# A change to a kernel

A Trainium2 kernel in Tile. Each change is traced through the code before it is run; then its result is given, and at the end why.

## The inputs

From the reference program:

~~~python
D_MODEL = 1024
BATCH = 1
SEQ = 256
DEPTH = 1
D_MIX = D_MODEL
D_CONV = D_MIX // 2
CONV_GROUPS = 8
D_GLA = D_MIX - D_CONV
GLA_HEADS = 4
HEAD_V = D_GLA // GLA_HEADS
HEAD_K = HEAD_V // 2
D_GLA_K = GLA_HEADS * HEAD_K
GATE_RANK = 16
GATE_NORMALIZER = 16.0
CHUNK = 64
D_FF = 2816
CONV_WIDTH = 3
EPS = 1e-6
SPLIT_SIZES = (D_CONV, D_CONV, D_CONV,
               D_GLA_K, D_GLA_K, D_GLA, D_GLA,
               GATE_RANK, GATE_RANK)
D_IN = sum(SPLIT_SIZES)
QBLK = 128
P_DIM = 256
MLA_HEADS = 8
Q_LORA = 256
KV_LORA = 128
NOPE_D = 64
ROPE_D = 32
V_D = 64
ROPE_THETA = 10000.0
ML_HEADS = 4
ML_HD = 128
ML_W = ML_HEADS * ML_HD
CONV_K = 4
MIX_W = MLA_HEADS * V_D + ML_W
IN_W = Q_LORA + KV_LORA + ROPE_D + ML_W + ML_W + ML_HEADS + ML_HEADS
N_GROUPS = 4
EXPERTS_PER_GROUP = 8
N_EXPERTS = N_GROUPS * EXPERTS_PER_GROUP
TOP_K = 2
D_EXPERT = 256
MOE_BLK = 128
_drawn_inputs = setup_inputs
def setup_inputs(seed=0):
    out = dict(first_inputs(seed))
    for name, value in second_inputs(seed + 1).items():
        if name != "x":
            out[name + "_2"] = value
    return out
def setup_inputs(seed=0):
    import zlib
    import numpy as np
    out = dict(_drawn_inputs(seed))
    spreads = {}
    factors = {'gate_bias_fwd': 2.871,
     'gate_bias_bwd': 2.804,
     'q_norm_g_2': 8.0,
     'kv_norm_g_2': 7.984,
     'conv_b_2': 3.882,
     'b_igate_2': 64.0,
     'mh_norm_g_2': 13.791,
     'ml_skip_2': 24.863,
     'b_router_group_2': 64.0,
     'b_router_expert_2': 42.057,
     'norm_ple_g_2': 64.0,
     'norm_ffn_g_2': 6.189}
    for name, (base, spread) in spreads.items():
        noise = np.random.default_rng([zlib.crc32(name.encode()), seed]).standard_normal(out[name].shape)
        drawn = base * np.exp(spread * noise) if base else spread * noise
        out[name] = jnp.asarray(drawn.astype(out[name].dtype))
    for name, factor in factors.items():
        out[name] = (out[name] * factor).astype(out[name].dtype)
    return out
~~~

## The kernel

This version passes the check below. Parts that the changes do not touch are left out, as marked.

~~~python
import itertools
import math
from contextlib import ExitStack
import numpy as np
import concourse.bass as bass
import concourse.tile as tile
from concourse import mybir
FT = mybir.dt.float32
FR = mybir.dt.float32r
BF = mybir.dt.bfloat16
I32 = mybir.dt.int32
U32 = mybir.dt.uint32
AF = mybir.ActivationFunctionType
OP = mybir.AluOpType
AX = mybir.AxisListType
PSUM = bass.MemoryType.PSUM
T = 256
D = 1024
KT = 8
FF = 22
EPS = 1e-6
QUADS = (4, 6, 8, 10, 12, 14)
BLOCKS = [(4, 6), (0, 1), (2, 3), (8, 10), (12, 14)]
UNITS = [g for b in BLOCKS for g in b]
SPARE = 6
AFTER = UNITS[UNITS.index(SPARE) + 1]
COLS = {}
def _col_layout():
    at = 0
# ... lines 30 to 36 stand in the diff
NCOL = _col_layout()
WARM = 10
class Act:
    SETS = {AF.Exp: "natural_log_exp_and_others", AF.Ln: "natural_log_exp_and_others", AF.Silu: "silu_and_others",
            AF.Tanh: "silu_and_others", AF.Sin: "silu_and_others"}
# ... lines 42 to 44 left out
        self.now, self.users, self.load, self.block = None, [], None, None
# ... lines 46 to 48 left out
    def table(self, name):
        b = self.tc.nc.cur_bb
        if b is not self.block:
# ... lines 52 to 57 left out
    def activation(self, out, in_, func, **kw):
        name = self.SETS.get(func)
        if name:
            self.table(name)
        i = self.eng.activation(out, in_, func, **kw)
        if name:
            if self.load is not None:
                self.order(i.ins, self.load)
            self.users.append(i.ins)
        return i
class Kern:
    def __init__(self, ctx, tc, I, out, dump=None):
        self.ctx, self.tc, self.I, self.out, self.dump = ctx, tc, I, out, dump
        self.keep = None
        self.nc = tc.nc
        self.V, self.A, self.PE, self.SP, self.G = self.nc.vector, Act(tc), self.nc.tensor, self.nc.sync, self.nc.gpsimd
    def col(self, name, i=0, rows=slice(None)):
        at, n = COLS[name]
        return self.cols[rows, at + i:at + i + 1]
    def split(self, hl, src, scale=None, eng=None):
        h, l = hl if isinstance(hl, tuple) else (hl[:, 0], hl[:, 1])
        if scale is None:
            a = self.A.activation(h, src, AF.Copy)
            v = (eng or self.V).tensor_tensor(l, src, h.bitcast(FT), op=OP.subtract)
        else:
            a = self.A.activation(h, src, AF.Copy, scale=scale)
            v = self.V.scalar_tensor_tensor(l, src, scale, h.bitcast(FT), op0=OP.mult, op1=OP.subtract)
# ... lines 85 to 87 left out
    def mm3(self, ps, wH, wL, xH, xL, first, last):
        self.mm(ps, wH, xH, first, False)
        self.mm(ps, wH, xL, False, False)
        self.mm(ps, wL, xH, False, last)
    def mm(self, ps, lhsT, rhs, first=True, last=True):
        return self.kept(self.PE.matmul(ps, lhsT, rhs, start=first, stop=last, skip_group_check=True))
    def warm(self, n, ps=None):
        ps = ps or self.bank()
# ... lines 96 to 98 left out
    def kept(self, i):
        if self.keep:
            if self.keep is not True:
                self.A.order(i.ins, self.keep.ins)
            self.keep = i
        return i
    def rsqrt(self, out, src):
        self.A.activation(out, src, AF.Ln, bias=self.epsc[:, 0:1])
        self.A.activation(out, out, AF.Exp, scale=-0.5)
    def acc(self, name="acc"):
        return self.pp.tile([128, 512], FT, name=name, tag="acc", bufs=4)
    def bank(self, name="mm"):
        return self.pp.tile([128, 512], FT, name=name, tag="mm", bufs=4)
# ... lines 112 to 132 left out
    def _prep(self, eng=None):
        u = self.n_prep
        pg, i = self.where[u]
        while pg not in self.raw_t:
# ... lines 137 to 153 left out
    def pump(self, after=(), most=4, eng=None, ahead=3):
# ... lines 155 to 161 left out
        bank = bank or self.bank
        ps = [bank(), bank()]
# ... lines 164 to 179 left out
    def rows_product(self, acc, hls, acts, first, last):
        for b in range(4):
            for i, (hl, a) in enumerate(zip(hls, acts)):
                for s in range(2):
                    ms = slice((2 * b + s) * 128, (2 * b + s + 1) * 128)
                    self.mm3(acc[b][:, s * T:(s + 1) * T], hl[:, 0, ms], hl[:, 1, ms], a[:, 0], a[:, 1],
                             first and i == 0 and s == 0, last and i == len(hls) - 1)
    def run(self):
        tc, ctx = self.tc, self.ctx
        self.const = ctx.enter_context(tc.tile_pool(name="const", bufs=1))
# ... lines 190 to 199 left out
        self.lp = ctx.enter_context(tc.tile_pool(name="long", bufs=1, reuse_waits="tile"))
        with tc.tile_pool(name="b1", bufs=1) as self.b1:
# ... lines 202 to 212 left out
    def consts(self):
        V, G, c = self.V, self.G, self.const
        jp = self.bm.tile([128, 128], I32, name="jp")
        G.iota(jp, pattern=[[1, 128]], base=0, channel_multiplier=-1)
        self.ident = c.tile([128, 128], FT, name="ident")
        V.tensor_scalar(self.ident, jp, 0, None, op0=OP.is_equal)
        self.ident1 = self.bm.tile([128, 128], FT, name="ident1")
        V.tensor_scalar(self.ident1, self.ident, 1.0, None, op0=OP.add)
        self.upper = self.bm.tile([128, 128], I32, name="upper")
# ... lines 222 to 230 stand in the diff
        I, b1, c, bm = self.I, self.b1, self.const, self.bm
        mm, mm3, col = self.mm, self.mm3, self.col
        self.cols = c.tile([128, NCOL], FT, name="cols")
        xT = self.xT = c.tile([128, KT, T], FT, name="xT", tag="c8")
        self.onb = c.tile([128, 128], BF, name="onb")
# ... lines 236 to 242 left out
        A.dma_start(self.cols, I["cols"])
        self._load()
        SP.dma_start(*self.first_page[0])
        SP.dma_start(lr_raw, I["w_lr"])
        SP.dma_start(*self.first_page[1])
        for j in range(1, 4):
            if j == 2:
                SP.dma_start(*self.first_page[2])
# ... lines 251 to 257 stand in the diff
        G.memset(self.epsc[:, 1:2], 1.0)
        xHL = self.two("xHL", [128, KT, T])
        sq = b1.tile([128, KT, T], FT, name="sq", tag="w8", bufs=3)
        lrw = bm.tile([128, 2, KT, 32], FR, name="lrw")
        self.split(lrw, lr_raw)
        for kt in range(KT):
            self.split((xHL[0][:, kt], xHL[1][:, kt]), xT[:, kt], col("g_mix", kt))
# ... lines 265 to 277 left out
        rb_b2 = rb[:, None, :].to_broadcast([128, 2, T])
        rb2_b2 = rb2[:, None, :].to_broadcast([128, 2, T])
# ... lines 280 to 293 left out
        V.scalar_tensor_tensor(q, pq, 0.125, rb_b2, op0=OP.mult, op1=OP.mult)
        V.tensor_tensor(k, pk, rb_b2, op=OP.mult)
        V.tensor_tensor(rb2, rb, rb, op=OP.mult)
# ... lines 297 to 305 left out
        for s in range(4):
            src = ppre[s // 2][:, (s % 2) * T:(s % 2 + 1) * T]
            A.activation(e[:, s], src, AF.Abs, bias=col("gate_bias", s))
            V.tensor_scalar(mn[:, s], src, col("gate_bias", s), 0.0, op0=OP.add, op1=OP.min)
        A.activation(e, e, AF.Exp, scale=-1.0)
        A.activation(e, e, AF.Ln, bias=self.epsc[:, 1:2])
# ... lines 312 to 324 left out
        A.activation(en, cmf, AF.Exp, scale=-1.0 / 16)
        A.activation(ep, cmf, AF.Exp, scale=1.0 / 16)
        A.activation(fac, fac, AF.Exp, scale=1.0 / 16)
# ... lines 328 to 349 left out
        for g, pg in enumerate(self.strips()):
            V.tensor_tensor(sgo[:, 2 * g:2 * g + 2], pg, rb_b2, op=OP.mult)
        ps = [[self.acc() for r in range(2)] for d in range(2)]
        at = bm.tile([128, 2, 2, 2, 128], FT, name="at")
# ... lines 354 to 360 left out
        pt = self.bank()
# ... lines 362 to 403 left out
        V.tensor_tensor(gcr, pc, rb2_b2, op=OP.mult)
        V.tensor_tensor(u0, pv_, gcr, op=OP.mult)
# ... lines 406 to 432 left out
        V.tensor_tensor(gcr, pc, rb2_b2, op=OP.mult)
        pv_, pb = self.strips()
        V.tensor_tensor(u1, pv_, gcr, op=OP.mult)
# ... lines 436 to 438 left out
        acc = [self.acc() for _ in range(4)]
# ... lines 440 to 452 left out
    def boundary(self, acc, xT, g_post, g_next, xHL, fill):
        V, A, b1, mm, col = self.V, self.A, self.b1, self.mm, self.col
        sq = b1.tile([128, KT, T], FT, name="sqy", tag="w8", bufs=3)
        y = b1.tile([128, KT, T], FT, name="yg", tag="w8", bufs=3)
        ps = self.bank()
# ... lines 458 to 472 left out
        before = {}
        def seq(eng, i):
            if eng in before:
                A.order(i.ins, before[eng].ins)
            before[eng] = i
# ... lines 478 to 517 left out
        ps = self.bank()
        before = self.last_mm
        self.A.order(self.mm(ps[:, 0:T], self.onesD, self.sq[:, 0]).ins, before.ins)
        self.rsqrt(out, ps[:, 0:T])
    def feed_forward(self):
        V, A, b1, col, tc = self.V, self.A, self.b1, self.col, self.tc
# ... lines 524 to 528 left out
        acc = [self.acc() for _ in range(4)]
        NG = FF // 2
        aHL = {}
        for n in range(NG + 1):
            for m in {NG - 2: (NG - 2, NG - 1), NG - 1: (), NG: ()}.get(n, (n,)):
                pg = self.strips()
# ... lines 535 to 578 left out
    def consts2(self, ff, done):
        V, A, G, SP, c, b2c, I, col = self.V, self.A, self.G, self.SP, self.const, self.b2c, self.I, self.col
        def memset(out, value):
            A.order(G.memset(out, value).ins, self.folded.ins)
        self.w_m = b2c.tile([128, 3, 4, 128], FT, name="w_m")
        SP.dma_start(self.w_m, I["w_m"])
        self.wr = c.tile([128, KT, 36], FT, name="wr")
# ... lines 586 to 588 left out
        at = COLS["g_moe"][0]
# ... lines 590 to 598 left out
        V.tensor_scalar(ang[r], ang[r], col("rope", 0, r), None, op0=OP.mult)
        V.tensor_scalar(kk[r], ang[r], 1.0 / (2 * math.pi), col("rope", 1, r), op0=OP.mult, op1=OP.add)
        V.tensor_scalar(kk[r], kk[r], 12582912.0, None, op0=OP.add)
# ... lines 602 to 604 left out
        V.tensor_scalar(ang[r], ang[r], col("rope", 2, r), 3.1415925, op0=OP.add, op1=OP.min)
        V.tensor_scalar(ang[r], ang[r], -3.1415925, None, op0=OP.max)
        A.activation(cs[r], ang[r], AF.Sin)
        V.tensor_scalar(cs[r], cs[r], col("rope", 3, r), None, op0=OP.mult)
        tri = self.tri = b2c.tile([128, 384], FT, name="tri")
        memset(tri, 0.0)
        for a0 in (0, 256):
            G.affine_select(out=tri[:, a0:a0 + 128], in_=tri[:, a0:a0 + 128], pattern=[[1, 128]], base=0,
                            channel_multiplier=-1, compare_op=OP.is_ge, fill=1e30)
# ... lines 614 to 631 left out
    def ple(self, n, pHL):
        hl = self.take().rearrange("p a (k n) -> p a k n", k=2)
        ns = slice(n * 512, (n + 1) * 512)
# ... lines 635 to 642 left out
    def block2(self):
        tc = self.tc
        V, A, G, PE, SP = self.V, self.A, self.G, self.PE, self.SP
        mm, mm3, col = self.mm, self.mm3, self.col
        lp = self.lp
        ring = self.ctx.enter_context(tc.tile_pool(name="ring0", bufs=1, reuse_waits="tile"))
        self.first = {j: ring.tile([128, 2048], FT, name="pg", tag=f"pg{j}") for j in (15, 16)}
# ... lines 650 to 662 left out
        first_pt = [b2.tile([128, 384], FT, name="pt", tag="pt", bufs=3)]
# ... lines 664 to 672 left out
        V.tensor_tensor(fz[g], pmi[g, 0], r3[g], op=OP.mult)
# ... lines 674 to 676 left out
        A.activation(fe[g], fz[g], AF.Abs, bias=col("gate_if", 1, g))
        A.activation(fe[g], fe[g], AF.Exp, scale=-1.0)
        A.activation(fe[g], fe[g], AF.Ln, bias=self.epsc[g, 1:2])
# ... lines 680 to 694 left out
            V.tensor_scalar(fz[g], fz[g], col("gate_if", 1, g), 0.0, op0=OP.add, op1=OP.min)
            V.tensor_tensor_scan(out=bb[g], data0=fz[g], data1=fe[g], initial=0.0, op0=OP.add, op1=OP.subtract)
            V.scalar_tensor_tensor(rows[g, 0], iz[g], col("gate_if", 0, g), bb[g], op0=OP.add, op1=OP.subtract)
# ... lines 698 to 709 left out
        for b, ps in enumerate(self.strips(lambda kt: compressed() if kt == 4 else None, bank=self.acc)):
# ... lines 711 to 719 left out
        for b, ps in enumerate(pz):
            V.tensor_tensor(sz[:, 2 * b:2 * b + 2], ps, r3b, op=OP.mult)
        hl = self.take()
        for h in range(4):
            ps = self.bank()
            for s in range(2):
                ws = slice((2 * h + s) * 64, (2 * h + s + 1) * 64)
# ... lines 727 to 770 left out
        def attend(hp, p0, p1):
            po = self.acc()
            for s in range(2):
# ... lines 774 to 778 left out
                pt = first_pt.pop() if first_pt else b2.tile([128, 384], FT, name="pt", tag="pt", bufs=3)
# ... lines 780 to 784 left out
                hs = slice(h * 64, (h + 1) * 64)
# ... lines 786 to 892 left out
        ring = self.ctx.enter_context(tc.tile_pool(name="ring", bufs=1, reuse_waits="tile"))
        self.first.update({j: ring.tile([128, 2048], FT, name="pg", tag=f"pg{j}") for j in range(13)})
        self.rings.update({j: ring for j in range(13)})
        self.load_pages(self.slots.index("raw", 3))
        acc = [[self.acc() for n in range(2)] for t in range(2)]
# ... lines 898 to 902 left out
        def part(t, n, kts, c0=0, c1=512):
            ts, ns = slice(t * 128, (t + 1) * 128), slice(n * 512 + c0, n * 512 + c1)
# ... lines 905 to 934 left out
        seq = self.seq
# ... lines 936 to 957 left out
    def seq(self, e, i, n=None):
        for j in [i] if n is None else itertools.islice(i, n):
            if e in self.seqs:
                self.A.order(j.ins, self.seqs[e].ins)
            self.seqs[e] = j
    def x3_init(self, ps):
        self.x3_ps = ps
        self.x3 = self.const.tile([128, 2, D], FT, name="x3", tag="c8")
        self.x3T = self.lp.tile([128, 2, KT, 128], FT, name="x3T", tag="hlB1")
        self.ss = self.lp.tile([128, 5], FT, name="ss")
        self.r4 = self.lp.tile([128, 2], FT, name="r4")
# ... lines 969 to 975 left out
    def x3_squares(self, t, n, junk):
        return self.A.activation(junk[:, 4 * n:4 * n + 4].rearrange("p k m -> p (k m)"), self.x3_ps[t][n], AF.Square,
                                 accum_out=self.ss[:, 2 * t + n:2 * t + n + 1])
# ... lines 979 to 986 left out
    def x3_columns(self, t, n, k0=0, k1=4, pt=None):
        pt = pt or self.bank()
# ... lines 989 to 998 left out
    slots = ["hlB0", 15, 16, 0, "raw", 3, 1, 2, 4, 5, 6, 12, 11, 9, 7, 8, 10, "raw", "raw", "hlA0", "hlA1", 13, "hlB1"]
    NS = len(slots)
    def page_init(self):
        self.n_page, self.last_page = 0, None
        self.order, self.done, self.tiles = [], set(), {}
# ... lines 1004 to 1006 left out
        for g in UNITS:
            up = [k for j in range(4) for k in self.places(g, j)]
            self.todo += down + up if g == AFTER else up + down
# ... lines 1010 to 1013 left out
    def places(g, j):
        return [(g, j), (g + 1, j)] if g in QUADS else [(g, j)]
    def page(self, src, dt=FT):
        j = self.slots[self.n_page % self.NS]
# ... lines 1018 to 1022 left out
        else:
            t = self.first.pop(j, None) or self.rings[j].tile([128, 2048], dt, name="pg", tag=f"pg{j}")
        if src is not None:
            i = self.SP.dma_start(t if len(src.shape) == 2 else t.rearrange("p (e n) -> p e n", e=2), src)
            if self.last_page is not None:
# ... lines 1028 to 1030 left out
    def load_pages(self, n=None):
        if n is None:
            n = self.NS + next((i for i, k in enumerate(self.order) if k not in self.done), len(self.order))
        while self.todo and self.n_page < n:
            g, j = k = self.todo.pop(0)
# ... lines 1036 to 1042 left out
        V = self.V
        yi = pool.tile([128, n], I32, name="rs_i", tag="rs_i", bufs=2)
        t = pool.tile([128, n], FT, name="rs_t", tag="rs_t", bufs=2)
        V.tensor_scalar(yi, x.bitcast(I32), 1, None, op0=OP.logical_shift_right)
# ... lines 1047 to 1053 left out
    def moe(self):
        tc, lp = self.tc, self.lp
        V, A, G, PE, I = self.V, self.A, self.G, self.PE, self.I
        mm, col, seq = self.mm, self.col, self.seq
        ctx = self.ctx
        self.rings[13] = ctx.enter_context(tc.tile_pool(name="ring2", bufs=1, reuse_waits="tile"))
        self.first[13] = self.rings[13].tile([128, 2048], FT, name="pg", tag="pg13")
        mp = self.mp = ctx.enter_context(tc.tile_pool(name="moe", bufs=1, side="right", reuse_waits="tile"))
        pages, load_pages = self.epages, self.load_pages
# ... lines 1063 to 1069 stand in the diff
        ics = [places(0, 512 * UNITS[0])]
        ie = mp.tile([1, 32], BF, name="ie")
        G.iota(ie, pattern=[[256, 32]], base=0, channel_multiplier=0, allow_small_or_imprecise_dtypes=True)
        ig = mp.tile([128, 8], FT, name="ig")
        G.iota(ig, pattern=[[1024, 8]], base=0, channel_multiplier=0, allow_small_or_imprecise_dtypes=True)
        upb, onb = self.upb, self.onb
        x3, r4 = self.x3, self.r4
# ... lines 1077 to 1083 stand in the diff
            yield V.scalar_tensor_tensor(gh[:, t], ic, c1, gh[:, t], op0=OP.is_equal, op1=OP.add)
        prk = self.logits[1]
        def ranks(t):
            at = prk[:, 64 + 32 * t:96 + 32 * t]
            mm(at, onb[0:1], ie, True, False)
# ... lines 1089 to 1092 left out
        def codes(t):
            for n in range(2):
                yield V.scalar_tensor_tensor(jo[:, t, n], self.routed[t][0][:, n], 1.0, prk[:, 64 + 32 * t:96 + 32 * t],
                                             op0=OP.mult, op1=OP.mult, accum_out=cw[:, n, t:t + 1])
            yield from one_hot(ics[0], gh0, t, cw[:, 0, t:t + 1], cw[:, 1, t:t + 1])
        ghs, xgs = {0: gh0}, {}
        gps = {}
        def gather_mm(b, k2, t):
            gh = ghs[b]
            ps = gps.get((b, k2)) or gps.setdefault((b, k2), self.bank())
            for k in range(2):
                kt = 2 * k2 + k
                mm(ps[:, k * T:(k + 1) * T], x3[:, t, kt * 128:(kt + 1) * 128], gh[:, t], t + k == 0, t == 1)
        def gather(b, k2, pin=lambda e, i: None):
            if b not in xgs:
                xgs[b] = [mp.tile([128, KT, 128], FT, name="xg", tag="xg", bufs=2) for _ in range(2)]
            xg = xgs[b]
# ... lines 1110 to 1112 left out
            ps = gps.pop((b, k2))
            for k in range(2):
                kt = 2 * k2 + k
                pin(A, A.activation(xg[0][:, kt], ps[:, k * T:k * T + 128], AF.Copy, scale=col("g_moe", kt)))
            for k in range(2):
# ... lines 1118 to 1123 stand in the diff
            seq(V, steps, 1)
            seq(V, one, 1)
        gps[0, 0] = self.warm(7)
        for k2 in range(2):
            gather_mm(0, k2, 0)
# ... lines 1129 to 1136 left out
        counts = mp.tile([1, 34], I32, name="counts")
        most = rt[0][:, 0:2]
        seq(V, V.tensor_copy(counts[:, 0:32], pmx[0:1]))
        seq(V, V.tensor_reduce(most[:, 0:1], pmx, axis=AX.X, op=OP.max))
        seq(V, V.tensor_reduce(most[:, 1:2], pmx[:, 2 * QUADS[0]:2 * QUADS[0] + 4 * len(QUADS)], axis=AX.X, op=OP.max))
        pu = self.bank()
        gather(0, 0, seq)
        gather(0, 1, seq)
        gather(0, 2)
        for t in range(2):
            seq(A, A.activation(rt[t][:, 4:8], rt[t][:, 4:8], AF.Exp, accum_out=rt[t][:, 8:9]))
            seq(A, A.activation(rt[t][:, 3:4], rt[t][:, 3:4], AF.Exp))
# ... lines 1149 to 1182 stand in the diff
                return [(slice(32 * i, 32 * i + 32), g + i // 2, i % 2) for i in range(4)]
            return [(slice(64 * e, 64 * e + 64), g, e) for e in range(2)]
        def up(g, ps=None, kts=range(KT)):
            at = UNITS.index(g)
            xg = xgs[at // 2][at % 2]
            ps = ps or self.bank()
            for kt in kts:
                for es, pg, e in experts(g):
                    mm(ps[es], xg[:, kt, es], pages[pg, kt // 2][:, e, kt % 2], kt == 0, kt == KT - 1)
# ... lines 1192 to 1201 stand in the diff
            for f in range(2):
                self.kept(PE.transpose(ps[:, f * 128:(f + 1) * 128], a[:, f * 128:(f + 1) * 128], self.ident))
            at = mp.tile([128, 2, 128], FT, name="eat", tag="eat")
# ... lines 1205 to 1211 stand in the diff
                if g == UNITS[-1]:
                    self.warm(6, ps)
                ns = slice(n * 512, (n + 1) * 512)
                for f in range(2):
# ... lines 1216 to 1230 stand in the diff
        up(UNITS[0], pu, range(4))
        self.keep = None
        gather(0, 3)
# ... lines 1234 to 1275 stand in the diff
            self.keep = None
# ... lines 1277 to 1287 stand in the diff
        scatter(UNITS[-1])
        self.tail(acc, wpg)
    def route(self, t, scr):
        V, pw = self.V, self.pw
        lg, gl, eq, lm, other, rt, s = (scr[:, a:b] for a, b in ((0, 32), (32, 36), (36, 68), (68, 100), (164, 168),
# ... lines 1293 to 1295 left out
        yield V.scalar_tensor_tensor(scr[:, 0:36], self.logits[t][:, 0:36], self.r4[:, t:t + 1], self.br, op0=OP.mult,
                                     op1=OP.add)
        def first(out, x, m, compare):
            n = x.shape[-1]
            yield V.tensor_reduce(m, x, axis=AX.X, op=OP.max)
            yield V.scalar_tensor_tensor(eq[:, 0:n], x, m, pw[:, 0:n], op0=OP.is_equal, op1=OP.mult, accum_out=s)
            yield V.tensor_scalar(out, eq[:, 0:n], 2.0, s, op0=OP.mult, op1=compare)
        yield from first(other, gl, rt[:, 0:1], OP.is_le)
        yield V.scalar_tensor_tensor(lm.rearrange("p (g e) -> p g e", g=4), other[:, :, None].to_broadcast([128, 4, 8]),
                                     -1e30, lg.rearrange("p (g e) -> p g e", g=4), op0=OP.mult, op1=OP.add)
        yield from first(oh[:, 0], lm, rt[:, 1:2], OP.is_gt)
        yield V.scalar_tensor_tensor(lm, oh[:, 0], -3e30, lm, op0=OP.mult, op1=OP.add)
        yield from first(oh[:, 1], lm, rt[:, 2:3], OP.is_gt)
# ... lines 1309 to 1331 stand in the diff
                for j in range(6):
                    G.dma_start(pg[j // 2][:, (j % 2) * 1024:(j % 2 + 1) * 1024],
# ... lines 1334 to 1341 stand in the diff
                    ps = self.bank()
                    ks = slice(kt * 128, (kt + 1) * 128)
                    for t in range(2):
                        mm(ps[:, 0:NS], self.x3[:, t, ks], gh[:, t], t == 0, t == 1)
                    V.tensor_scalar(xg[:, kt], ps[:, 0:NS], col("g_moe", kt), None, op0=OP.mult)
                for q in range(chunks):
                    ps = self.bank()
                    for kt in range(KT):
# ... lines 1350 to 1369 stand in the diff
                    at = mp.tile([128, 2, n], FT, name="eato", tag="eat")
                    V.tensor_copy(at, pt[:, 0:2 * n].rearrange("p (f s) -> p f s", f=2))
                    y = mp.tile([128, D], FT, name="yo", tag="y")
                    w = pg[2].rearrange("p (h f c) -> p h f c", h=2, f=2)
                    for h in range(2):
                        hs = slice(h * 512, (h + 1) * 512)
# ... lines 1376 to 1382 stand in the diff
            V.tensor_scalar(ids, ids, 256.0, None, op0=OP.add)
    def tail(self, acc, wpg):
        lp, mp = self.lp, self.mp
        V, A, PE, SP, I = self.V, self.A, self.PE, self.SP, self.I
        gf = mp.tile([128, D], FT, name="gf", tag="xg", bufs=2)
        SP.dma_start(gf, self.bcast_rows(I["g_final"], D))
        last = dict(zip("AV", self.last))
        def seq(e, i):
            A.order(i.ins, last[e].ins)
            last[e] = i
            return i
        def split(hl, src, scale=None):
            for e, i in zip("AV", self.split(hl, src, scale)):
                seq(e, i)
        hls = [self.page(None, FR).rearrange("p (a n) -> p a n", a=2) for _ in range(KT)]
        def weight(kt):
            split(hls[kt], wpg[kt // 2][:, (kt % 2) * 1024:(kt % 2 + 1) * 1024], self.col("g_ple", kt))
        x4 = self.page(None).rearrange("p (t n) -> p t n", t=2)
        if self.dump == "x4":
            for t in range(2):
                for n in range(2):
                    V.tensor_copy(x4[:, t, n * 512:(n + 1) * 512], acc[t][n])
            SP.dma_start(self.out, x4)
# ... lines 1406 to 1412 stand in the diff
            ps = self.bank()
            for k in range(4):
                kt = 4 * n + k
                PE.transpose(ps[:, k * 128:(k + 1) * 128], x4[:, t, kt * 128:(kt + 1) * 128], self.ident)
            split(xHL[t][:, :, half[n]], ps)
        def product(ps, t, ns, kt):
            ks = slice(kt * 128, (kt + 1) * 128)
            self.mm3(ps, xHL[t][:, 0, ks], xHL[t][:, 1, ks], hls[kt][:, 0, ns], hls[kt][:, 1, ns], kt == 0, kt == KT - 1)
        seq("V", V.tensor_copy(x4[:, 0, half[0]], acc[0][0]))
        weight(0)
        seq("A", A.activation(x4[:, 0, half[1]], acc[0][1], AF.Copy))
# ... lines 1424 to 1426 left out
        def squares(t):
            for n in range(2):
                seq("A", A.activation(tmp[:, n], x4[:, t, half[n]], AF.Square, accum_out=ss[:, 2 * t + n:2 * t + n + 1]))
        for kt in range(KT):
            if kt == 4:
                seq("V", V.tensor_copy(x4[:, 1, half[0]], acc[1][0]))
                seq("A", A.activation(x4[:, 1, half[1]], acc[1][1], AF.Copy))
# ... lines 1434 to 1443 left out
        for t in range(2):
# ... lines 1445 to 1447 left out
            self.rsqrt_col(mp, r5[:, t:t + 1], s1, 1)
        out = self.page(None).rearrange("p (t n) -> p t n", t=2)
        s6 = mp.tile([128, 4], FT, name="s6")
        r6 = mp.tile([128, 2], FT, name="r6")
        turn = iter((0, 1) * 3)
        def piece(ps, t, ns):
            th = tmp[:, next(turn), 0:ns.stop - ns.start]
            seq("A", A.activation(th, ps, AF.Tanh, scale=r5[:, t:t + 1]))
            seq("V", V.scalar_tensor_tensor(th, th, 1.0, self.pl[:, t, ns], op0=OP.add, op1=OP.mult))
            seq("V", V.tensor_tensor(x4[:, t, ns], x4[:, t, ns], th, op=OP.add))
            return th
        def gain(eng, t, ns):
            eng.tensor_tensor(x4[:, t, ns], x4[:, t, ns], gf[:, ns], op=OP.mult)
        for n in range(2):
            th = piece(ps0[n], 0, half[n])
            A.activation(th, x4[:, 0, half[n]], AF.Square, accum_out=s6[:, n:n + 1])
        V.tensor_tensor(s6[:, 0:1], s6[:, 0:1], s6[:, 1:2], op=OP.add)
        V.tensor_scalar(s6[:, 0:1], s6[:, 0:1], 1.0 / D, EPS, op0=OP.mult, op1=OP.add)
        self.rsqrt_col(mp, r6[:, 0:1], s6[:, 0:1], 1)
        for n in range(2):
            gain(self.G, 0, half[n])
        cuts = [slice(0, 512), slice(512, 768), slice(768, 1024)]
        for i, ns in enumerate(cuts):
            ps = self.bank()[:, 0:ns.stop - ns.start]
# ... lines 1472 to 1476 left out
            else:
                seq("V", V.scalar_tensor_tensor(th, x4[:, 1, ns], 1.0, x4[:, 1, ns], op0=OP.mult, op1=OP.mult,
                                                accum_out=s6[:, 1 + i:2 + i]))
            if i < 2:
                gain(self.G, 1, ns)
# ... lines 1482 to 1487 left out
        A.activation(r6[:, 1:2], s6[:, 3:4], AF.Ln, bias=s6[:, 1:2], scale=1.0 / D)
        A.activation(r6[:, 1:2], r6[:, 1:2], AF.Exp, scale=-0.5)
        gain(V, 1, cuts[2])
        A.activation(out[:, 1, half[0]], x4[:, 1, half[0]], AF.Copy, scale=r6[:, 1:2])
# ... lines 1492 to 1494 left out
def _strip(w, cols):
    k = w.shape[0] // 128
    return w[:, cols].reshape(k, 128, -1).transpose(1, 0, 2)
def _unit(a):
    return np.ascontiguousarray(a).reshape(128, 1024)
def _pages(units):
    assert len(units) % 2 == 0
    u = np.stack(units).reshape(len(units) // 2, 2, 128, 1024).transpose(0, 2, 1, 3)
    return np.ascontiguousarray(u).reshape(len(units) // 2, 128, 2048)
def layout(x):
    f = np.float32
    g = {k: np.asarray(v) for k, v in x.items()}
    A = {}
    A["xT"] = np.ascontiguousarray(g["x"][0].T.reshape(8, 128, T).transpose(1, 0, 2))
    cols = np.zeros((128, NCOL), f)
    def put(name, a):
        at, n = COLS[name]
        a = np.asarray(a, f)
        cols[:a.shape[1], at:at + n] = a.reshape(n, -1).T
# ... lines 1514 to 1518 left out
    put("gate_bias", np.concatenate([g["gate_bias_fwd"].reshape(2, 128), g["gate_bias_bwd"].reshape(2, 128)]))
# ... lines 1520 to 1528 left out
    put("g_moe", g["norm_ffn_g_2"].reshape(8, 128))
    put("g_ple", g["norm_ple_g_2"].reshape(8, 128))
    at = COLS["gate_if"][0]
    cols[32:36, at] = g["b_igate_2"][0]
    cols[32:36, at + 1] = g["b_fgate_2"][0]
    at = COLS["rope"][0]
    inv = (f(1) / np.power(f(10000.0), np.arange(0, 32, 2, dtype=f) / f(32))).astype(f)
    cols[64:128, at] = np.tile(inv, 4)
    cols[64:96, at + 1] = 0.25
    cols[64:96, at + 2] = math.pi / 2
# ... lines 1539 to 1550 stand in the diff
    A["w_lr"] = np.ascontiguousarray(_strip(w_in, ar(3072, 3104)))
    up = np.zeros((32, 512), f)
    up[0:16, 0:256] = g["gate_up_fwd"][0]
    up[16:32, 256:512] = g["gate_up_bwd"][0]
    A["gate_up"] = up
    units = []
    def four(w, starts):
        c4 = _strip(w, np.concatenate([ar(at, at + 128) for at in starts]))
# ... lines 1559 to 1580 left out
    A["pos"] = np.ascontiguousarray(g["positions_2"][0])
    w = g["w_in_2"][0]
    sw = np.concatenate([ar(16, 32), ar(0, 16)])
    misc = np.zeros((1024, 128), f)
# ... lines 1585 to 1589 left out
    four(np.concatenate([misc, w[:, 256:384], w[:, 0:256]], 1), (0, 128, 256, 384))
# ... lines 1591 to 1593 left out
    units.append(_unit(np.concatenate([w[:, :, :64].reshape(128, 512), w[:, :, 64:].reshape(128, 512)], 1)))
    w = g["w_uq_2"][0].reshape(2, 128, 8, 96).transpose(1, 2, 0, 3)
    w = np.concatenate([w, w[..., 64 + sw]], -1)
    for h in range(2):
        units.append(_unit(w[:, 4 * h:4 * h + 4]))
    units.append(np.zeros((128, 1024), f))
# ... lines 1600 to 1602 left out
    A["w_m"] = np.ascontiguousarray(np.stack([g["w_mq_2"][0], g["w_mk_2"][0], g["w_mv_2"][0]]).transpose(2, 0, 1, 3))
    A["pT"] = np.ascontiguousarray(g["p_2"][0, 0].T.reshape(2, 128, T).transpose(1, 0, 2))
    wr = np.concatenate([g["w_router_expert_2"][0], g["w_router_group_2"][0]], 1)
    A["w_r"] = np.ascontiguousarray(_strip(wr, ar(36)))
    A["b_r"] = np.concatenate([g["b_router_expert_2"][0], g["b_router_group_2"][0]])
    gu = np.concatenate([g["w_gate_e_2"][0], g["w_up_e_2"][0]], -1).reshape(32, 4, 2, 128, 512).transpose(0, 1, 3, 2, 4)
# ... lines 1609 to 1628 left out
~~~

## The check

Each version is built for the chip and then run in the instruction-level simulator with its race detector on. The run must end, and the outputs must be finite and agree with the reference within bounds. A version can fail by a data race, a semaphore race, a deadlock, NaN or inf, wrong values, a read of memory that it has not written, or a refusal by the build. The simulator fills memory that was never written with NaN and refuses most reads of bytes that still belong to an earlier tile. Tile gives a tile its slot at its first write; tiles of one tag take their slots in the order in which the code first writes them, while other ready work may be reordered; a deadlock over slots is found when the kernel is built.

## Change 1, to the kernel above

~~~diff
--- before.py
+++ after.py
@@ -30,7 +30,7 @@
     for name, n in (("g_mix", 8), ("g_mix_post", 8), ("g_ffn", 8), ("g_ffn_post", 8), ("conv_a", 12),
                     ("gate_bias", 4), ("head_norm", 1), ("conv_ffn", 132), ("g_mix2", 8), ("g_q", 2),
                     ("g_kv", 1), ("conv_w", 16), ("conv_b", 4), ("mh_norm", 4), ("ml_skip", 4),
-                    ("g_moe", 8), ("g_ple", 8), ("gate_if", 2), ("rope", 4), ("slot", 16)):
+                    ("g_moe", 8), ("g_ple", 8), ("gate_if", 2), ("rope", 4)):
         COLS[name] = (at, n)
         at += n
     return at
@@ -222,9 +222,6 @@
         V.tensor_scalar(self.upper, jp, 0, None, op0=OP.is_gt)
         self.upb = c.tile([128, 128], BF, name="upb")
         V.tensor_scalar(self.upb, jp, 0, None, op0=OP.is_gt)
-        self.ones = c.tile([128, 128], FT, name="ones")
-        G.memset(self.ones, 1.0)
-        self.onesh = c.tile([128, 128], FT, name="onesh")
         G.memset(self.onesh, 1.0 / 128)
     def mixer(self, bm_cm):
         V, A, G, PE, SP = self.V, self.A, self.G, self.PE, self.SP
@@ -251,7 +248,8 @@
             SP.dma_start(xT[:, 2 * j:2 * j + 2], I["xT"][:, 2 * j:2 * j + 2])
         self._load()
         self._load()
-        self.onesD = c.tile([128, 128], FT, name="onesD")
+        ones = c.tile([128, 2, 128], FT, name="ones", tag="ones")
+        self.onesD, self.onesh = ones[:, 0], ones[:, 1]
         G.memset(self.onesD, 1.0 / D)
         self.epsc = c.tile([128, 2], FT, name="epsc")
         G.memset(self.epsc[:, 0:1], EPS)
@@ -1063,7 +1061,7 @@
         load_pages(self.NS - 2)
         def places(b, base=0):
             n = 32 if BLOCKS[b][0] in QUADS else 64
-            ic = mp.tile([128, T], FT, name="ic", tag="ic")
+            ic = self.const.tile([128, T], FT, name="ic", tag="ones")
             G.iota(ic.rearrange("p (e r) -> p e r", r=n), pattern=[[256, T // n], [1, n]], base=base, channel_multiplier=0,
                    allow_small_or_imprecise_dtypes=True)
             return ic
@@ -1077,7 +1075,7 @@
         scr = mp.tile([128, 308], FT, name="scr", tag="y")
         jo = scr[:, 0:128].rearrange("p (t n e) -> p t n e", t=2, n=2)
         pk = self.pk
-        cw = mp.tile([128, 5, 2], FT, name="cw")
+        cw = mp.tile([128, 4, 2], FT, name="cw")
         gh0 = mp.tile([128, 2, T], FT, name="gh", tag="gh")
         def one_hot(ic, gh, t, c0, c1):
             yield V.tensor_scalar(gh[:, t], ic, c0, None, op0=OP.is_equal)
@@ -1118,6 +1116,10 @@
                 kt = 2 * k2 + k
                 pin(V, V.tensor_scalar(xg[1][:, kt], ps[:, k * T + 128:(k + 1) * T], col("g_moe", kt), None, op0=OP.mult))
         self.keep = True
+        for t in range(2):
+            for n in range(2):
+                ns = slice(n * 512, n * 512 + 512)
+                seq(A, A.activation(x3[:, t, ns], x3[:, t, ns], AF.Copy, scale=r4[:, t:t + 1]))
         ranks(0)
         steps, one = self.route(1, scr[:, 128:308]), codes(0)
         for _ in range(4):
@@ -1149,34 +1151,35 @@
             seq(V, V.scalar_tensor_tensor(rt[t][:, 8:9], rt[t][:, 3:4], 1.0, rt[t][:, 8:9], op0=OP.add, op1=OP.mult))
             V.reciprocal(cw[:, 2, t:t + 1], rt[t][:, 8:9])
             V.tensor_tensor(cw[:, 3, t:t + 1], cw[:, 2, t:t + 1], rt[t][:, 3:4], op=OP.mult)
-        V.tensor_copy(cw[:, 4], r4)
         V.scalar_tensor_tensor(most[:, 1:2], most[:, 1:2], 32.0, most[:, 0:1], op0=OP.add, op1=OP.max)
         V.tensor_copy(counts[:, 32:34], most[0:1])
         cg = mp.tile([128, 2, 2, 8], FT, name="cg")
         load_pages(self.NS)
         acc = self.x3_ps
         gts = {}
+        def code(b, n, t):
+            at = BLOCKS[b][0] // 2
+            return cg[:, n, t, at:at + 1] if b else cw[:, n, t:t + 1]
         def gather_prep(b):
-            gh = mp.tile([128, 2, T], FT, name="gh", tag="gh")
+            ghs[b] = mp.tile([128, 2, T], FT, name="gh", tag="gh")
             if b == 1 or (BLOCKS[b][0] in QUADS) != (BLOCKS[b - 1][0] in QUADS):
                 ics.append(places(b))
-            at = BLOCKS[b][0] // 2
             for t in range(2):
-                list(one_hot(ics[-1], gh, t, cg[:, 0, t, at:at + 1], cg[:, 1, t, at:at + 1]))
-            ghs[b] = gh
-        def scatter_prep(g):
-            gt = mp.tile([128, T], FT, name="gt", tag="gt", bufs=2)
-            ws = mp.tile([128, 4], FT, name="wsl", tag="wsl", bufs=3)
-            pid = col("slot", g)
-            V.tensor_scalar(gt, rowb[:, 0], pid, None, op0=OP.is_equal)
-            V.scalar_tensor_tensor(gt, rowb[:, 1], pid, gt, op0=OP.is_equal, op1=OP.add)
-            jk = mp.tile([128, T], FT, name="jk", tag="ea")
-            for n in range(2):
-                V.scalar_tensor_tensor(jk, rowb[:, n], pid, rowb[:, 2 + n], op0=OP.is_equal, op1=OP.mult,
-                                       accum_out=ws[:, n:n + 1])
-            V.tensor_tensor(ws[:, 2:3], ws[:, 0:1], ws[:, 1:2], op=OP.add)
-            V.scalar_tensor_tensor(jk, gt, 1.0, rowb[:, 4], op0=OP.mult, op1=OP.mult, accum_out=ws[:, 3:4])
-            gts[g] = (gt, ws[:, 2:3], ws[:, 3:4])
+                list(one_hot(ics[-1], ghs[b], t, code(b, 0, t), code(b, 1, t)))
+        def weights(i):
+            w = mp.tile([128, 2, 2, 128], FT, name="w", tag="y")
+            ic = ics[-1][:, (i % 2) * 128:(i % 2 + 1) * 128]
+            for t in range(2):
+                for n in range(2):
+                    V.tensor_scalar(w[:, t, n], ic, code(i // 2, n, t), cw[:, 2 + n, t:t + 1], op0=OP.is_equal, op1=OP.mult)
+                V.tensor_tensor(w[:, t, 0], w[:, t, 0], w[:, t, 1], op=OP.add)
+            return w
+        def weights_t(i, w):
+            ps = self.bank()
+            for t in range(2):
+                self.kept(PE.transpose(ps[:, t * 128:(t + 1) * 128], w[:, t, 0], self.ident))
+            gts[UNITS[i]] = mp.tile([128, T], FT, name="gt", tag="gt", bufs=2)
+            A.activation(gts[UNITS[i]], ps[:, 0:T], AF.Copy)
         ys = {}
         def experts(g):
             if g in QUADS:
@@ -1192,10 +1195,10 @@
             if kts[-1] == KT - 1:
                 self.used(g, range(4))
             return ps
-        def glu(g, ps):
-            a = mp.tile([128, T], FT, name="ea", tag="ea")
-            A.activation(a, ps[:, 0:T], AF.Silu, scale=gts[g][2])
-            V.scalar_tensor_tensor(a, ps[:, T:2 * T], gts[g][2], a, op0=OP.mult, op1=OP.mult)
+        def glu(ps):
+            a = self.const.tile([128, T], FT, name="ea", tag="wr")
+            A.activation(a, ps[:, 0:T], AF.Silu)
+            V.tensor_tensor(a, ps[:, T:2 * T], a, op=OP.mult)
             return a
         def act_t(a):
             ps = self.bank()
@@ -1205,7 +1208,6 @@
             V.tensor_copy(at, ps[:, 0:T].rearrange("p (f s) -> p f s", f=2))
             return at
         def down(g, at):
-            ws = gts[g][1]
             y = mp.tile([128, D], FT, name="y", tag="y")
             for n in range(2):
                 ps = self.bank()
@@ -1216,15 +1218,15 @@
                     for es, pg, e in experts(g):
                         mm(ps[es], at[:, f, es], pages[pg, 4 + n][:, e, f], f == 0, f == 1)
                 if n:
-                    v = V.tensor_scalar(y[:, ns], ps, ws, None, op0=OP.mult)
+                    v = V.tensor_copy(y[:, ns], ps)
                 else:
-                    a = A.activation(y[:, ns], ps, AF.Copy, scale=ws)
+                    a = A.activation(y[:, ns], ps, AF.Copy)
             self.last = a, v
             ys[g] = y
             if g != SPARE:
                 self.used(g, (4, 5))
         def scatter(g):
-            gt, y = gts.pop(g)[0], ys.pop(g)
+            gt, y = gts.pop(g), ys.pop(g)
             for n in range(2):
                 for t in range(2):
                     mm(acc[t][n], gt[:, t * 128:(t + 1) * 128], y[:, n * 512:(n + 1) * 512], False, g == UNITS[-1])
@@ -1234,42 +1236,32 @@
         up(UNITS[0], pu, range(4, KT))
         V.tensor_tensor(cg, cw[:, 0:2, :, None].to_broadcast([128, 2, 2, 8]),
                         ig[:, None, None].to_broadcast([128, 2, 2, 8]), op=OP.subtract)
-        rowb = mp.tile([128, 5, T], FT, name="rowb", tag="rowb")
-        pr = [self.bank(), self.bank()]
-        for t in range(2):
-            dg = mp.tile([128, 5, 128], FT, name="dg", tag="y")
-            V.tensor_tensor(dg, self.ident[:, None].to_broadcast([128, 5, 128]),
-                            cw[:, :, t, None].to_broadcast([128, 5, 128]), op=OP.mult)
-            mm(pr[0], self.ones, dg[:, 0:4].rearrange("p n k -> p (n k)"))
-            A.activation(rowb[:, 0:4, t * 128:(t + 1) * 128], pr[0].rearrange("p (n k) -> p n k", n=4), AF.Copy)
-            if t == 0:
-                pr[0] = self.bank()
-            mm(pr[1][:, t * 128:(t + 1) * 128], self.ones, dg[:, 4])
-        A.activation(rowb[:, 4], pr[1][:, 0:T], AF.Copy)
-        scatter_prep(UNITS[0])
+        weights_t(0, weights(0))
         for i, g in enumerate(UNITS):
             prev, after = UNITS[i - 1] if i else None, UNITS[i + 1] if i + 1 < len(UNITS) else None
-            a = glu(g, pu)
+            a = glu(pu)
             b = i // 2 + 1 if i // 2 + 1 < len(BLOCKS) else None
-            if b and i % 2 == 0:
-                gather_prep(b)
             self.keep = True
             if b and i % 2:
                 gather(b, 2)
                 gather(b, 3)
             if after is None:
                 at = act_t(a)
-            if prev is not None and g not in (AFTER, UNITS[-2]):
+            if prev is not None and g != AFTER:
                 scatter(prev)
             if prev is not None and after is not None:
                 at = act_t(a)
+            if after is not None:
+                w = weights(i + 1)
+            if b and i % 2 == 0:
+                gather_prep(b)
             if after is not None and g != SPARE:
                 pu = up(after)
+            if after is not None:
+                weights_t(i + 1, w)
             if b and i % 2 == 0:
                 gather(b, 0)
                 gather(b, 1)
-            if g == UNITS[-2]:
-                scatter(prev)
             if prev is None:
                 at = act_t(a)
             down(g, at)
@@ -1277,11 +1269,9 @@
             if g == SPARE:
                 scatter(g)
                 load_pages()
-                self.overflow(acc, cw, rowb, counts)
+                self.overflow(acc, cw, counts)
                 self.used(g, (4, 5))
                 pu = up(after)
-            if after is not None:
-                scatter_prep(after)
             load_pages()
         wpg = [self.page(I["wpg"][j]) for j in range(4)]
         self.pl = self.page(self.pl_dram).rearrange("p (t n) -> p t n", t=2)
@@ -1309,23 +1299,21 @@
         yield V.tensor_tensor(self.pk[:, t], oh[:, 0], oh[:, 1], op=OP.add)
         yield V.tensor_tensor(rt[:, 3:4], rt[:, 2:3], rt[:, 1:2], op=OP.subtract)
         yield V.tensor_scalar(rt[:, 4:8], gl, rt[:, 0:1], None, op0=OP.subtract)
-    def overflow(self, acc, cw, rowb, counts):
+    def overflow(self, acc, cw, counts):
         tc, nc = self.tc, self.nc
         most = nc.values_load(counts[:, 33:34], min_val=0, max_val=T + 32)
         with tc.If(most > 64):
-            self.more_places(2 * QUADS[0], 4 * len(QUADS), 32, 32, 1, acc, cw, rowb, counts)
+            self.more_places(2 * QUADS[0], 4 * len(QUADS), 32, 32, 1, acc, cw, counts)
             most = nc.values_load(counts[:, 32:33], min_val=0, max_val=T)
             with tc.If(most > 64):
-                self.more_places(0, 32, 64, 96, 2, acc, cw, rowb, counts)
-    def more_places(self, first, n_experts, rank, n, chunks, acc, cw, rowb, counts):
+                self.more_places(0, 32, 64, 96, 2, acc, cw, counts)
+    def more_places(self, first, n_experts, rank, n, chunks, acc, cw, counts):
         V, A, G, PE, SP, I, mp = self.V, self.A, self.G, self.PE, self.SP, self.I, self.mp
         mm, col = self.mm, self.col
         pg = [self.tiles[k] for j in (4, 5) for k in self.places(SPARE, j)]
         NS = n * chunks
-        ids = self.const.tile([128, NS + chunks], FT, name="ids", tag="wr")
-        base = first * 256 + rank
-        G.iota(ids[:, 0:NS], pattern=[[1, NS]], base=base, channel_multiplier=0, allow_small_or_imprecise_dtypes=True)
-        G.iota(ids[:, NS:], pattern=[[n, chunks]], base=base, channel_multiplier=1, allow_small_or_imprecise_dtypes=True)
+        ids = pg[3][:, 1536:1536 + NS]
+        G.iota(ids, pattern=[[1, NS]], base=first * 256 + rank, channel_multiplier=0, allow_small_or_imprecise_dtypes=True)
         with self.tc.For_i(first, first + n_experts, 1) as e:
             count = self.nc.values_load(counts[:, bass.ds(e, 1)], min_val=0, max_val=T)
             with self.tc.If(count > rank):
@@ -1334,8 +1322,8 @@
                                 I["we"][bass.ds(e * 6 + j, 1)].rearrange("o p n -> p (o n)"))
                 gh = mp.tile([128, 2, NS], FT, name="gho", tag="gh")
                 for t in range(2):
-                    V.tensor_scalar(gh[:, t], ids[:, 0:NS], cw[:, 0, t:t + 1], None, op0=OP.is_equal)
-                    V.scalar_tensor_tensor(gh[:, t], ids[:, 0:NS], cw[:, 1, t:t + 1], gh[:, t],
+                    V.tensor_scalar(gh[:, t], ids, cw[:, 0, t:t + 1], None, op0=OP.is_equal)
+                    V.scalar_tensor_tensor(gh[:, t], ids, cw[:, 1, t:t + 1], gh[:, t],
                                            op0=OP.is_equal, op1=OP.add)
                 xg = pg[3][:, 0:KT * NS].rearrange("p (k s) -> p k s", k=KT)
                 for kt in range(KT):
@@ -1350,20 +1338,18 @@
                         w = pg[kt // 4].rearrange("p (k n) -> p k n", k=4)
                         mm(ps[0:n], xg[:, kt, q * n:(q + 1) * n], w[:, kt % 4], kt == 0, kt == KT - 1)
                     gt = mp.tile([128, T], FT, name="gto", tag="gt", bufs=2)
-                    jk = mp.tile([128, T], FT, name="jko", tag="ea")
-                    ws = mp.tile([128, 4], FT, name="wso", tag="wsl", bufs=3)
-                    pid = ids[0:n, NS + q:NS + q + 1]
-                    V.tensor_scalar(gt[0:n], rowb[0:n, 0], pid, None, op0=OP.is_equal)
-                    V.scalar_tensor_tensor(gt[0:n], rowb[0:n, 1], pid, gt[0:n], op0=OP.is_equal, op1=OP.add)
-                    for i in range(2):
-                        V.scalar_tensor_tensor(jk[0:n], rowb[0:n, i], pid, rowb[0:n, 2 + i], op0=OP.is_equal, op1=OP.mult,
-                                               accum_out=ws[0:n, i:i + 1])
-                    V.tensor_tensor(ws[0:n, 2:3], ws[0:n, 0:1], ws[0:n, 1:2], op=OP.add)
-                    V.scalar_tensor_tensor(jk[0:n], gt[0:n], 1.0, rowb[0:n, 4], op0=OP.mult, op1=OP.mult,
-                                           accum_out=ws[0:n, 3:4])
-                    a = mp.tile([128, T], FT, name="eao", tag="ea")
-                    A.activation(a[0:n], ps[0:n, 0:T], AF.Silu, scale=ws[0:n, 3:4])
-                    V.scalar_tensor_tensor(a[0:n], ps[0:n, T:2 * T], ws[0:n, 3:4], a[0:n], op0=OP.mult, op1=OP.mult)
+                    for t in range(2):
+                        w = mp.tile([128, 2, n], FT, name="wo", tag="y")
+                        for i in range(2):
+                            V.tensor_scalar(w[:, i], ids[:, q * n:(q + 1) * n], cw[:, i, t:t + 1], cw[:, 2 + i, t:t + 1],
+                                            op0=OP.is_equal, op1=OP.mult)
+                        V.tensor_tensor(w[:, 0], w[:, 0], w[:, 1], op=OP.add)
+                        pt = self.bank()
+                        PE.transpose(pt[0:n, 0:128], w[:, 0], self.ident)
+                        V.tensor_copy(gt[0:n, t * 128:(t + 1) * 128], pt[0:n, 0:128])
+                    a = self.const.tile([128, T], FT, name="eao", tag="wr")
+                    A.activation(a[0:n], ps[0:n, 0:T], AF.Silu)
+                    V.tensor_tensor(a[0:n], ps[0:n, T:2 * T], a[0:n], op=OP.mult)
                     pt = self.bank()
                     for f in range(2):
                         PE.transpose(pt[:, f * n:(f + 1) * n], a[0:n, f * 128:(f + 1) * 128], self.ident[0:n, 0:n])
@@ -1376,7 +1362,7 @@
                         ps = self.bank()
                         for f in range(2):
                             mm(ps[0:n], at[:, f], w[:, h, f], f == 0, f == 1)
-                        V.tensor_scalar(y[0:n, hs], ps[0:n], ws[0:n, 2:3], None, op0=OP.mult)
+                        V.tensor_copy(y[0:n, hs], ps[0:n])
                     for t in range(2):
                         for h in range(2):
                             mm(acc[t][h], gt[0:n, t * 128:(t + 1) * 128], y[0:n, h * 512:(h + 1) * 512], False, False)
@@ -1406,7 +1392,7 @@
             return
         xHL = [self.page(None, FR).rearrange("p (a n) -> p a n", a=2) for _ in range(2)]
         ss = mp.tile([128, 4], FT, name="ss5")
-        tmp = mp.tile([128, 2, 512], FT, name="tmp", tag="rowb")
+        tmp = mp.tile([128, 2, 512], FT, name="tmp", tag="xg", bufs=2)
         r5 = mp.tile([128, 2], FT, name="r5")
         half = [slice(0, 512), slice(512, 1024)]
         def transposed(t, n):
@@ -1539,12 +1525,6 @@
     cols[64:96, at + 3] = 1.0
     cols[96:112, at + 3] = -1.0
     cols[112:128, at + 3] = 1.0
-    at = COLS["slot"][0]
-    p = np.arange(128)
-    for n in range(16):
-        cols[:, at + n] = (2 * n + p // 64) * 256 + p % 64
-    for n in QUADS:
-        cols[:, at + n] = (2 * n + p // 32) * 256 + p % 32
     A["cols"] = cols
     w_in = g["w_in"][0]
     ar = np.arange
~~~

### Trace

1. The hunks, in order.
- `COLS` loses `"slot"`; the last hunk removes the matching fill in `layout`.
- `consts`: the tile `self.ones`, its memset and the allocation of `self.onesh` go. `G.memset(self.onesh, 1.0 / 128)` stays.
- `mixer`: a new tile `ones` [128, 2, 128], tag `"ones"`, in `const`; `self.onesD` and `self.onesh` become its halves.
- `places`: `ic` moves to `const`, tag `"ones"`.
- `cw` shrinks from [128, 5, 2] to [128, 4, 2].
- Four in-place ScalarE copies scale `x3` by `r4` before `ranks(0)`.
- `cw[:, 4]` goes; `code`, `weights` (tile `w`, tag `"y"`) and `weights_t` (one `mm` bank, tile `gt`) replace `scatter_prep`.
- `glu`: `a` moves to `const`, tag `"wr"`; the scales go.
- `down` and `scatter`: `y` is an unscaled copy; `gts` holds only `gt`.
- `rowb`, `dg` and the `pr` banks go; the unit loop is reordered.
- `overflow` and `more_places`: `rowb` goes; `ids` becomes a slice of `pg[3]`; `gt` is built by transpose; `wo` takes tag `"y"`, `eao` tag `"wr"`.
- `tail`: `tmp` moves to tag `"xg"`, bufs 2.

2. `self.onesh` while the kernel is traced. After the change `consts` ends with `G.memset(self.onesh, 1.0 / 128)`, and the line that allocated the tile just above it is removed. `Kern.__init__` is printed whole and sets `ctx, tc, I, out, dump, keep, nc, V, A, PE, SP, G`, nothing called `onesh`. The one new assignment is `self.onesD, self.onesh = ones[:, 0], ones[:, 1]` inside `mixer`. Has that line run when `consts` reads the attribute? Only if `consts` is called after it.

3. Where `consts` is called. The call is in lines left out. `consts` uses `self.const` and `self.bm`, and `mixer` opens with `I, b1, c, bm = self.I, self.b1, self.const, self.bm`, so both need only the pools. The printed run from line 243 to 264, partly in the diff, is continuous: DMAs, three `_load()` calls, `onesD`, `epsc`, `xHL`, `sq`, `lrw`, the splits. No call stands there. Three places remain: `run` (202 to 212), `mixer` 236 to 242, or `mixer` from 265 on.
- In the first two, Python reaches `self.onesh` before any assignment and raises an attribute error while the kernel is traced, so no kernel is built.
- In the third, the assignment has run, and the memset writes `ones[:, 1]` before its readers.
The change was laid out so that the memset stayed in `consts` and the allocation moved beside `onesD`. `onb`, `onesD` and `epsc` are constants already made in `mixer`, not in `consts`, which fits `mixer` making the earliest constants itself and `consts` being called once the first loads and splits are issued. The printed lines do not fix which holds, so this stays an open risk and no finding.

4. Tag `"ones"`, one slot. `ones` is 256 fp32 per partition and `ic` is T = 256, the same 1 KiB. The first `ic` write, `places(0, 512 * UNITS[0])`, waits for the release of `ones`. The printed reader of `onesD` is at line 520, in `norm_factor`; `moe` and `tail` print no reader, as they use `onb`, `ident` and `rsqrt_col`. `ics.append(places(b))` fires for b = 1 (quads to pairs) and b = 3 (back to quads). `weights(i + 1)` is written before `gather_prep(b)`: i = 0 gives `weights(1)` on `ics[0]`, then the new `ic`; i = 1 gives `weights(2)` on the b = 1 tile; i = 4 gives `weights(5)` (block 2, pairs) before `places(3)`; i = 5 gives `weights(6)` on the quad tile. Each `ic` is read only before its successor is written.

5. Codes. Block 0 has base 512·4 = 2048 = expert 8 · 256, compared with raw `cw[:, n]`, which `code` returns for b = 0. For b = 3, `at` = 4 and `ig[4]` = 4096 = expert 16 · 256, the first expert of unit 8. The column half `(i % 2) * 128` matches `xg[0]`/`xg[1]` in `gather`. `w[:, t, 0]` is token by slot and holds the gate weight; its transpose is slot by token, as `scatter` needs for `lhsT`. The weight thus moves from `y` into `gt`, applied once.

6. Scaling `x3`. `acc = self.x3_ps` is the PSUM accumulator, separate from the SBUF tile `x3`, so the residual is untouched. `route` reads PSUM logits and `r4` itself. The remaining `x3` readers, `gather_mm` and `more_places`, now get normalised rows, and both Silu scales are removed. `codes(0)` uses `self.routed[0]`, so `route(0)` and with it `r4[:, 0]` precede; `route(1)` follows at once and reads `r4[:, 1]`, whose writer is left out. `seq(A, ...)` chains onto earlier traced instructions only.

7. Tag `"y"`, one slot. `scr` is last read through `rt[t]` for `cw[:, 3]`, before `weights(0)`. i = 0: `w(1)`, `weights_t`, then `y` of unit 4. i = 1 (g = 6 = SPARE): `scatter(4)` frees `y`, `w(2)`, `weights_t(2)`, `down(6)`, `scatter(6)`. i = 2 (AFTER = 0): no scatter is due. i = 8: `scatter(prev)` now precedes `weights(9)`, which is why the `UNITS[-2]` case was dropped. No `w` waits on a later scatter.

8. Tag `"gt"`, two slots. At i = 1, `gt(4)` is freed, `gt(6)` and `gt(0)` are live. `scatter(6)` precedes `overflow`, so `gto` finds one slot while `gt(0)` holds the other; successive `gto` tiles free each other after their matmuls. In a middle trip `gt(prev)` goes before `gt(after)` is made, two live at most.

9. Tag `"wr"`. `self.wr` (288 fp32) was last read for the logits; `a` is 256 and is consumed by `act_t` within its trip. `ids` has left this tag: it sits at columns 1536 to 1567, or to 1727 for NS = 192, while `xg` covers 0 to 8·192 − 1 = 1535. The DMAs fill `pg[0..2]` only. GpSimd writes SBUF, which is legal, and `down(6)` has read the page before.

10. PSUM and `tail`. `weights_t` writes two transposes into one bank with nothing accumulating; ScalarE copies it out. At i = 0, `pu`, the `weights_t` bank and the gather banks rotate through four slots, each freed by an earlier-traced reader. `pt[0:96, 0:128]` starts at partition 0. In `tail`, `gf` and `tmp` take the two 4 KiB `"xg"` slots, both after the last `up`.

11. Weighing. Slots, codes, weights and bounds close on printed lines. The riskiest new accesses are the `w` write into the single `"y"` slot, closed by `if prev is not None and g != AFTER: scatter(prev)` coming first, and the memset on `self.onesh`, which depends on an unprinted call site and would stop the build if `consts` ran before `mixer`'s assignment. With no fault shown by printed lines, the forecast is a pass, with a refusal at build as the main alternative.

Verdict before the run: it passes the check (chance of passing: 55 in 100).

### Result

The version deadlocked.

~~~text
DeadlockException: Deadlock detected!
Tile ic_5654 (needed by I-5655, InstIota from kernel.py::1065) is waiting for a slot of tag 'ones' of pool 'const' (bufs=1); all of that tag's slots are held by ic_4924.
Tile gto_5216 (needed by I-5135, BassTileConditionalBlock from kernel.py::1305) is waiting for a slot of tag 'gt' of pool 'moe' (bufs=2); only 1 of that tag's slots is held (by gt_5094), but this control-flow block can't start until as many are free as its body uses.
Tile pb_5447 (needed by I-5448, InstDMACopy from kernel.py::1024) is waiting for a slot of tag 'hlA1' of pool 'long' (bufs=1); all of that tag's slots are held by pb_4756.
If the tiles on a line above must be live at the same time, raise bufs= for their tag or give some of them another tag.
  line 1603, in kernel: with tile.TileContext(nc) as tc:
~~~

## Trying a fix

The deciding line is `gto`'s. Tag `gt` has two slots, and the control-flow block from `overflow` must find as many free as its body uses. With one held by `gt_5094` it cannot start, so it needs both: `more_places` makes one `gto` with `chunks` 1 and two with `chunks` 2. Order at i = 1 (`SPARE`): `scatter(4)`, `weights_t(2)` makes unit 0's `gt`, `scatter(6)`, block. That `gt` is read only by `scatter(0)` at i = 3, behind the block. Step 8 allowed one free slot. The `ic` and `pb` lines are likely just later work queued behind it. The change set this off by replacing `scatter_prep(after)`, which followed `overflow`. A repair must write this `gt` after the block; `weights` moves too, since `w` would hold the single `y` slot. A third slot costs space, and it would likely not be enough, as the block uses three `gto` tiles in all.

~~~diff
--- before.py
+++ after.py
@@ -1252,5 +1252,5 @@
             if prev is not None and after is not None:
                 at = act_t(a)
-            if after is not None:
+            if after is not None and g != SPARE:
                 w = weights(i + 1)
             if b and i % 2 == 0:
@@ -1258,5 +1258,4 @@
             if after is not None and g != SPARE:
                 pu = up(after)
-            if after is not None:
                 weights_t(i + 1, w)
             if b and i % 2 == 0:
@@ -1273,4 +1272,5 @@
                 self.used(g, (4, 5))
                 pu = up(after)
+                weights_t(i + 1, weights(i + 1))
             load_pages()
         wpg = [self.page(I["wpg"][j]) for j in range(4)]
~~~

At the block no `gt` is live: `scatter(4)` and `scatter(6)` have read theirs, and unit 0's comes later in code order. `y` is free too. `weights(2)` still reads the `ic` of b = 1, because i = 1 makes no new one. Two `gt` tiles are live at i = 2, as before. No tile is added. The main risk is a second fault hidden by the deadlock, in left-out lines or in the block's body. Chance of passing: 83 in 100.

The patched version passed the check.

The run confirms that writing unit 0's `gt` after `overflow` removes the deadlock and the check found no second fault behind it; the patched version was not run on a chip. The patch cures the fault: both `gt` slots are free at the block's entry. It gives up the early `weights(2)` in the `SPARE` trip. "A repair must write this `gt` after the block" is too strong: by the message, giving `gto` another tag, untested, could also leave the block enough free slots at entry.

## Why change 1 failed

A control-flow block is scheduled as one unit: it starts only when each tag whose tiles in the body are all first written there has as many free slots as its body uses, up to `bufs`. The rule comes from the message. Before the change, `scatter_prep(after)` stood below `self.overflow`, so no tile of the tag awaiting a later reader was held at the block's entry.

On a chip. The build stops while the instructions are being ordered, so no program exists and nothing reaches a chip.

The trace in hindsight. Step 8 went wrong: "`scatter(6)` precedes `overflow`, so `gto` finds one slot while `gt(0)` holds the other; successive `gto` tiles free each other after their matmuls." Its count was right, one held and one free. It assumed without checking that tiles inside `tc.If` take slots one at a time like straight-line code, whereas the block needs its slots free before it starts.

The printed diff showed the move: the removed `scatter_prep(after)` stood below `self.overflow`, and its replacement `weights_t(i + 1, w)` stands above it. `more_places(0, 32, 64, 96, 2, ...)` allocates `gto` inside `for q in range(chunks)`, so more than one tile of the tag.

Step 3's worry about `self.onesh` did not materialise: tracing reached scheduling, and the patched version leaves that line alone. Step 11's "Slots, codes, weights and bounds close on printed lines" was false for `gt`.

To carry over. When a change moves a tile's first write or last use across a `tc.If` block, or adds tiles to the block's body, count, for each tag whose tiles in the body are all first written there, how many slots are still held at entry by tiles that have a use after the block; free slots must cover what the body uses, up to `bufs`.
